# A change to a kernel

A Trainium2 kernel in Tile for eight cores. Each change is traced through the code before it is run; then its result is given, and at the end why.

## The inputs

From the reference program:

~~~python
D_MODEL = 1024
BATCH = 1
SEQ = 2048
DEPTH = 1
CHUNK = 64
D_MIX = D_MODEL
M_WIDTH = D_MIX // 2
M_HEADS = 4
M_HEAD_DIM = M_WIDTH // M_HEADS
M_CONV = 4
F_WIDTH = D_MIX // 4
F_HEADS = 4
F_HEAD_DIM = F_WIDTH // F_HEADS
Q_BLOCK = 128
C_WIDTH = D_MIX - M_WIDTH - F_WIDTH
C_GROUPS = 4
C_KERNEL = 31
RMS_EPS = 1e-6
LN_EPS = 1e-5
IN_WIDTHS = (M_WIDTH, M_WIDTH, M_WIDTH, M_WIDTH, M_WIDTH, M_HEADS, M_HEADS,
             F_WIDTH, F_WIDTH, F_WIDTH, F_WIDTH, F_HEADS,
             C_WIDTH, C_WIDTH, C_WIDTH)
D_IN = 5 * M_WIDTH + 2 * M_HEADS + 4 * F_WIDTH + F_HEADS + 3 * C_WIDTH
kernel_name = "hybrid_mlstm_fox_conformer_adaln"
_first_inputs = setup_float32
_narrow_inputs = setup_float32
~~~

The reference program's inputs, by name, type and shape, before any split over the cores:

~~~text
x: bfloat16 [1, 2048, 1024]
c: bfloat16 [1, 1024]
norm_g: bfloat16 [1, 1024]
w_ada: bfloat16 [1, 1024, 3072]
b_ada: bfloat16 [1, 3072]
w_in: bfloat16 [1, 1024, 4364]
b_in: bfloat16 [1, 4364]
m_conv_w: bfloat16 [1, 4, 1024]
m_conv_b: bfloat16 [1, 1024]
m_hn_g: bfloat16 [1, 512]
c_dw_w: bfloat16 [1, 31, 256]
c_dw_b: bfloat16 [1, 256]
c_ln_g: bfloat16 [1, 256]
c_ln_b: bfloat16 [1, 256]
w_out: bfloat16 [1, 1024, 1024]
final_g: bfloat16 [1024]
~~~

## The kernel

This version passes the check below. Parts that the changes do not touch are left out, as marked.

~~~python
import math
from concourse import mybir
import concourse.bass as bass
from concourse.libnrt import ArmIdentity
from concourse.kernels.custom_comms.operand import get_peer_info
AF = mybir.ActivationFunctionType
ALU = mybir.AluOpType
AX = mybir.AxisListType
BF = mybir.dt.bfloat16
F32 = mybir.dt.float32
NEG = -1.0e30
GROUPS = [list(range(8))]
def input_shard_spec():
    ax = ("core_a", "core_b", "hbm")
    return {"w_ada": (None, None, ax), "b_ada": (None, ax)}
def kernel(tc, ins, outs):
    nc = tc.nc
    V, S, P, T = nc.vector, nc.scalar, nc.gpsimd, nc.tensor
    pid = nc.partition_id()
    hf = pid % 2
    hd = pid // 2
    x, w_in, b_in = ins["x"][0], ins["w_in"][0], ins["b_in"]
# ... lines 23 to 29 left out
    with ExitStack() as es:
# ... lines 31 to 33 left out
        dram = es.enter_context(tc.tile_pool(name="dr", bufs=1, space=bass.MemoryType.DRAM))
        def sb(shape, dt, name, **kw):
            return pool.tile(shape, dt, name=name, **kw)
        def psA(name, dt=F32, shape=None):
            return pA.tile(shape or ([128, 512] if dt == F32 else [128, 1024]), dt, name=name, tag="A")
        def psB(name, shape=None):
            return pB.tile(shape or [128, 2, 512], F32, name=name, tag="B")
# ... lines 41 to 54 left out
        def ldx(b, j):
            nc.sync.dma_start(
                out=xs[:, b * 4 + 2 * j:b * 4 + 2 * j + 2, :],
                in_=x[ds(off[b] + j * 256, 256), :].rearrange("(j p) f -> p j f", p=128))
        def ldw(dst, c0, n, w, j):
            for i in range(j):
                with nc.allow_non_contiguous_dma(reason="weight columns"):
                    nc.sync.dma_start(out=dst[:, :, i * w:(i + 1) * w],
                                      in_=w_in.rearrange("(k p) n -> p k n", p=128)[:, :, ds(hd * w + (c0 + i * n), w)])
# ... lines 64 to 66 left out
        NB = 4364
# ... lines 68 to 87 left out
        dw2 = sb([31, 2, 64], BF, "dw2")
        def pick(dst, c0, n, w, j, row=None):
            V.tensor_copy(dst.rearrange("p (j w) -> p j w", w=w),
                          (rowt if row is None else row)[:, c0:c0 + n * j].rearrange("p (j n) -> p j n", n=n)[:, :, ds(hd * w, w)])
        def picks():
            pick(brow[:, 0:384], 1024, 512, 128, 3)
# ... lines 94 to 119 left out
        P.affine_select(out=triu[:], in_=onesF[:], compare_op=ALU.is_ge, fill=0.0, base=0,
                        pattern=[[1, 128]], channel_multiplier=-1)
# ... lines 122 to 127 left out
        P.affine_select(out=mq[:], in_=zer[:], compare_op=ALU.is_ge, fill=NEG, base=0,
                        pattern=[[-1, 128]], channel_multiplier=1)
        P.affine_select(out=mk[:], in_=zer[:], compare_op=ALU.is_ge, fill=NEG, base=0,
                        pattern=[[1, 128]], channel_multiplier=-1)
# ... lines 132 to 152 left out
        def rsqrt(dst, src, eps, w, p=128):
            P.tensor_scalar(out=dst, in0=src, scalar1=eps, scalar2=None, op0=ALU.add)
            P.tensor_tensor(dst, dst, mhalf[0:p, :].to_broadcast([p, w]), ALU.pow)
        es.enter_context(tc.manual_schedule(engines={mybir.EngineType.PE, mybir.EngineType.DVE,
# ... lines 157 to 163 left out
        cs = sb([128, 8], BF, "cs")
        V.scalar_tensor_tensor(out=cs[:], in0=cth[:], scalar=1.0, in1=C1[:, 0:8], op0=ALU.add, op1=ALU.mult)
        ss = sb([128, 9], F32, "ss")
        rr = sb([128, 9], F32, "rr")
# ... lines 168 to 174 left out
        def sumsq(i, src, n):
            if i % 2 == 0:
                S.activation(junk[0:n, :], src, AF.Square, accum_out=ss[0:n, i:i + 1])
            else:
                V.scalar_tensor_tensor(out=junk2[0:n, :], in0=src, scalar=1.0, in1=src, op0=ALU.mult, op1=ALU.mult,
                                       accum_out=ss[0:n, i:i + 1])
        def apply_r(i, src, dst, n):
            V.tensor_scalar(out=dst, in0=src, scalar1=rr[0:n, i:i + 1], scalar2=32.0, op0=ALU.mult, op1=ALU.mult)
        def tposes(b):
            for k2 in range(4):
# ... lines 185 to 190 left out
                for kk in range(2):
                    k = 2 * k2 + kk
                    if kk == 0:
                        V.tensor_scalar(out=hT[:, k, b, :], in0=tp[:, kk * 512:kk * 512 + 512], scalar1=scl[:, k:k + 1],
                                        scalar2=sft[:, k:k + 1], op0=ALU.mult, op1=ALU.add)
                    else:
                        S.activation(hT[:, k, b, :], tp[:, kk * 512:kk * 512 + 512], AF.Identity,
                                     bias=sft[:, k:k + 1], scale=scl[:, k:k + 1])
        def norm_s(b, p2):
            i0 = 4 * b + 2 * p2
            for i in (i0, i0 + 1):
                sumsq(i, xs[:, i, :], 128)
            rsqrt(rr[:, i0:i0 + 2], ss[:, i0:i0 + 2], 1024e-6, 2)
        def norm_a(b, p2):
            i0 = 4 * b + 2 * p2
            for i in (i0, i0 + 1):
                apply_r(i, xs[:, i, :], xn[:, i, :], 128)
        KR = 68
# ... lines 209 to 217 left out
        def foxproj(b):
            fp = psA("fp")
            for k in range(8):
                T.matmul(fp[:], lhsT=Wfq[:, k, :], rhs=hT[:, k, b, :], start=(k == 0), stop=(k == 7))
            gv = psA("gv")
            for r in range(4):
                o = gv[:, r * 67:r * 67 + 67]
                for k in range(8):
                    T.matmul(o, lhsT=hT[:, k, b, r * 128:r * 128 + 128], rhs=Wfg[:, k, :], start=(k == 0), stop=False)
                T.matmul(o, lhsT=onesr[:, 0:128], rhs=brow[:, 448:515], start=False, stop=True)
            return fp, gv
        def foxevac(b, fp, gv):
            gv3 = gv[:, 0:268].rearrange("p (r c) -> p r c", r=4)
            V.tensor_copy(Gl[:, 4 * b:4 * b + 4, :], gv3[:, :, 64:67])
            S.activation(KVl[b * 64:b * 64 + 64, 0:512], fp[64:128, :], AF.Identity, bias=C2[64:128, 2:3])
            V.tensor_scalar(out=Qa[0:64, b * 512:(b + 1) * 512], in0=fp[0:64, :], scalar1=C2[0:64, 2:3], scalar2=0.125,
                            op0=ALU.add, op1=ALU.mult)
            S.copy(KVl[:, 512 + b * 256:768 + b * 256].rearrange("p (r c) -> p r c", r=4), gv3[:, :, 0:64])
        mps = psA("mps")
        for j in range(3):
# ... lines 238 to 243 left out
        modl = sb([128, 3], F32, "modl")
        V.scalar_tensor_tensor(out=modl[:], in0=mps[:, 0:3], scalar=0.5, in1=C1[:, 16:19], op0=ALU.mult, op1=ALU.add)
        V.tensor_copy(Wfq[0:1, 0, 0:1], modl[0:1, 0:1])
        ldw(Wfq, 2568, 256, 64, 2)
# ... lines 248 to 268 left out
        scl = sb([128, 8], F32, "scl")
        V.scalar_tensor_tensor(out=scl[:], in0=modf[:, 8:16], scalar=1.0, in1=C1[:, 8:16], op0=ALU.add, op1=ALU.mult)
        sft = modf[:, 0:8]
        gcp = sb([128, 8], F32, "gcp")
# ... lines 273 to 285 left out
        hbm = sb([128, 2], F32, "hbm")
        V.tensor_scalar(out=hbm[:], in0=C2[:, 18:20], scalar1=0.5, scalar2=None, op0=ALU.mult)
        V.tensor_copy(C2[:, 32:63], ps[:, 32:63])
        c2 = lambda i: C2[:, i:i + 1]
        hb = sb([128, 4], F32, "hb")
        V.tensor_scalar(out=hb[:, 0:3], in0=C2[:, 7:10], scalar1=0.5, scalar2=None, op0=ALU.mult)
        V.tensor_scalar(out=hb[:, 3:4], in0=C2[:, 5:6], scalar1=0.5, scalar2=None, op0=ALU.mult)
        hb4 = sb([128, 1], F32, "hb4")
        V.tensor_scalar(out=hb4[:], in0=C2[:, 4:5], scalar1=0.5, scalar2=None, op0=ALU.mult)
        norm_s(1, 0)
        norm_s(1, 1)
# ... lines 297 to 307 left out
        for k in range(8):
            V.tensor_scalar(out=hTh[:, k, :], in0=tp[:, k * 64:k * 64 + 64], scalar1=scl[:, k:k + 1],
                            scalar2=sft[:, k:k + 1], op0=ALU.mult, op1=ALU.add)
        fpx = foxproj(1)
        foxevac(1, *fpx)
# ... lines 313 to 334 left out
        gdr = dram.tile([1, 1024], F32, name="gdr")
# ... lines 336 to 342 left out
        base = ((0, 512), (1536, 1024))
        def wol():
            V.tensor_copy(Wo[:, :, 0:1], KVa[:, :, 0:1])
            nc.sync.dma_start(out=Wo[:, 0:8:2, :], in_=w_out[0:512, :].rearrange("(h p) n -> p h n", p=128))
            nc.sync.dma_start(out=Wo[0:64, 1:8:2, :], in_=w_out[512:768, :].rearrange("(h p) n -> p h n", p=64))
            nc.sync.dma_start(out=Wo[64:128, 1:8:2, :], in_=w_out[768:1024, :].rearrange("(h p) n -> p h n", p=64))
            nc.sync.dma_start(out=fg[:], in_=ins["final_g"].rearrange("(o n) -> o n", o=1).to_broadcast([128, 1024]))
            for s in range(2):
                for h in range(2):
                    nc.sync.dma_start(out=xr[h * 64:h * 64 + 64, s, :], in_=x[ds(pid * 64 + base[s][h], 64), :])
        raws = [sb([128, 2, 544], BF, "raw%d" % i) for i in range(2)]
        qS, kS = [sb([128, 2, 512], BF, "act%d" % i) for i in range(2)]
        Vm = sb([128, 8, 129], BF, "Vm")
        P.memset(Vm[:, :, 128:129], 1.0)
        def kproj(i):
            raw = raws[i]
            for b in range(2):
                qp = psA("qp")
                for k in range(8):
                    T.matmul(qp[:], lhsT=Wqk[:, k, i * 128:i * 128 + 128], rhs=hT[:, k, b, :], start=(k == 0), stop=(k == 7))
                    if k == 3:
                        yield
                yield
                S.activation(raw[:, b, 32:544], qp[:], AF.Identity, bias=c2(i))
            hp = psA("hp")
            for k in range(8):
                T.matmul(hp[:, 0:64], lhsT=Wqk[:, k, i * 128:i * 128 + 128], rhs=hTh[:, k, :], start=(k == 0), stop=(k == 7))
            yield
            V.tensor_scalar(out=raw[:, 0, 0:32], in0=hp[:, 0:32], scalar1=c2(i), scalar2=hfc, op0=ALU.add, op1=ALU.mult)
            V.tensor_scalar(out=raw[:, 1, 0:32], in0=hp[:, 32:64], scalar1=c2(i), scalar2=None, op0=ALU.add)
        def cpg(i):
            raw, act = raws[i], (qS, kS)[i]
            for b in range(2):
                cp = psA("cp")
                for j in range(4):
                    T.matmul(cp[:], lhsT=dqk[:, 4 * i + j, :], rhs=raw[:, b, 29 + j:541 + j], start=(j == 0), stop=(j == 3))
                th = sb([128, 512], BF, "th%d%d" % (i, b), tag="th%d" % b)
                yield
                tb_ = sb([128, 512], BF, "tb%d%d" % (i, b), tag="tb%d" % b)
                S.activation(th[:], cp[:], AF.Tanh, scale=0.5, bias=hbm[:, i:i + 1])
                S.activation(tb_[:], cp[:], AF.Identity, bias=c2(18 + i))
                V.scalar_tensor_tensor(out=act[:, b, :], in0=th[:], scalar=1.0, in1=tb_[:], op0=ALU.add, op1=ALU.mult)
        gs = {}
        Sel = sb([16, 8], F32, "Sel")
        V.tensor_copy(Sel[:, 0:4], identF[0:16, ds(hf * 4, 4)])
        V.tensor_copy(Sel[:, 4:8], identF[0:16, ds(12 - hf * 4, 4)])
        SelB = sb([96, 8], BF, "SelB")
        V.memset(SelB[:], 0.0)
        for g3 in range(3):
            V.tensor_copy(SelB[32 * g3:32 * g3 + 16, :], Sel[:])
        ngS = sb([96, 128], BF, "ngS")
        V.memset(ngS[:], 0.0)
        ngr = sb([16, 128], F32, "ngr")
        ngm = sb([16, 128], BF, "ngm")
        hneg = sb([128, 2], F32, "hneg")
        V.tensor_scalar(out=hneg[:], in0=hsel[:, 0:2], scalar1=1.0, scalar2=1e30, op0=ALU.subtract, op1=ALU.mult)
        def gatesf():
            GP = sb([128, 2, 8, 3], F32, "GP")
# ... lines 401 to 404 left out
            XF = X3[:, 1:3, :].rearrange("p g c -> p (g c)")
            ga = sb([128, 32], F32, "ga")
            gb = sb([128, 32], F32, "gb")
            lf = sb([128, 32], F32, "lf")
            V.scalar_tensor_tensor(out=ga[:], in0=XF, scalar=-1.0, in1=XF, op0=ALU.mult, op1=ALU.min)
            S.preload_act_table_set("natural_log_exp_and_others")
            S.activation(gb[:], ga[:], AF.Exp)
            S.activation(gb[:], gb[:], AF.Ln, bias=1.0)
            S.preload_act_table_set("exp_and_others")
            V.scalar_tensor_tensor(out=lf[:], in0=XF, scalar=0.0, in1=gb[:], op0=ALU.min, op1=ALU.subtract)
            yield
            gps = psA("gps")
            T.matmul(gps[:, 0:32], lhsT=triu[:], rhs=lf[:], start=True, stop=True)
            T.matmul(gps[:, 32:64], lhsT=onesF[:], rhs=lf[:], start=True, stop=True)
            yield
            cin = sb([128, 2, 16], F32, "cin")
            for i in range(2):
                V.tensor_tensor_scan(cin[:, i, :], onesF[:, 0:16], gps[:, 32 + 16 * i:48 + 16 * i], 0.0, ALU.mult, ALU.add)
            cinf = cin[:].rearrange("p a b -> p (a b)")
            V.tensor_tensor(cinf, cinf, gps[:, 32:64], ALU.subtract)
            ARR = sb([128, 4, 16], F32, "ARR")
            AC = sb([128, 64], F32, "AC")
            V.memset(AC[:], 0.0)
            V.tensor_tensor(ARR[:, 1, :], cin[:, 0, :], gps[:, 0:16], ALU.add)
            V.tensor_tensor(AC[:, 32:48], cin[:, 1, :], gps[:, 16:32], ALU.add)
            V.tensor_tensor(ARR[:, 0, :], X3[:, 0, :], ARR[:, 1, :], ALU.subtract)
            V.tensor_copy(AC[:, 0:16], ARR[:, 0, :])
            yield
            aps = psA("aps")
            T.matmul(aps[0:64, 0:128], lhsT=AC[:], rhs=identF[:], start=True, stop=True)
            yield
            Lc = sb([16, 128], F32, "Lc")
            V.tensor_tensor_scan(Lc[:], onesF[0:16, :], aps[0:16, 0:128], 0.0, ALU.mult, ALU.max)
            cmD = sb([16, 16], F32, "cmD")
            V.tensor_scalar(out=cmD[:], in0=identF[0:16, 0:16], scalar1=Lc[:, 127:128], scalar2=None, op0=ALU.mult)
            ckF = sb([48, 128], F32, "ckF")
            CK = sb([48, 3, 128], BF, "CK")
            k_ = slice(32, 48)
            V.tensor_scalar(out=ckF[k_, :], in0=aps[32:48, 0:128], scalar1=-1.0, scalar2=None, op0=ALU.mult)
            V.tensor_copy(CK[k_, 0, :], ckF[k_, :])
            V.tensor_tensor(ckF[k_, :], ckF[k_, :], CK[k_, 0, :], ALU.subtract)
            V.tensor_copy(CK[k_, 1, :], ckF[k_, :])
            V.tensor_tensor(CK[k_, 2, :], ckF[k_, :], CK[k_, 1, :], ALU.subtract)
            ckd = dram.tile([3, 2048], BF, name="ckd")
            nc.sync.dma_start(out=ckd[:].rearrange("r (c t) -> c r t", c=16), in_=CK[k_, :, :])
            nc.sync.dma_start(out=K0[64:67, :], in_=ckd[:, 0:512])
            nc.sync.dma_start(out=K4[64:67, :], in_=ckd[:, ds(512 - hf * 512, 1024)])
            nc.sync.dma_start(out=Ko[64:67, 0:512], in_=ckd[:, ds(hf * 512, 512)])
            nc.sync.dma_start(out=Ko[64:67, 512:1024], in_=ckd[:, ds(1536 - hf * 512, 512)])
            yield
            T.matmul(aps[:, 128:144], lhsT=onesF[0:16, :], rhs=cmD[:], start=True, stop=True)
            yield
            GB = sb([128, 17], F32, "GB")
            V.memset(GB[:, 0:1], 0.0)
            V.tensor_tensor_scan(GB[:, 1:17], onesF[:, 0:16], aps[:, 128:144], 0.0, ALU.mult, ALU.max)
            V.tensor_tensor(cmD[:], GB[0:16, 0:16], identF[0:16, 0:16], ALU.mult)
            Pc = sb([16, 1], F32, "Pc")
            V.tensor_reduce(out=Pc[:], in_=cmD[:], op=ALU.add, axis=AX.X)
            ng = sb([16, 128], F32, "ng")
            V.tensor_scalar(out=ng[:], in0=Lc[:], scalar1=Pc[:], scalar2=-1.0, op0=ALU.max, op1=ALU.mult)
            V.tensor_copy(ngS[0:16, :], ng[:])
            V.tensor_tensor(ngr[:], ng[:], ngS[0:16, :], ALU.subtract)
            V.tensor_copy(ngm[:], ngr[:])
            V.tensor_tensor(ngS[64:80, :], ngr[:], ngm[:], ALU.subtract)
            V.tensor_copy(ngS[32:48, :], ngm[:])
            V.tensor_copy(ARR[:, 2, :], GB[:, 0:16])
            V.tensor_copy(ARR[:, 3, :], GB[:, 1:17])
            LOC = sb([128, 4, 8], F32, "LOC")
            V.tensor_copy(LOC[:, :, 0:4], ARR[:, :, ds(hf * 4, 4)])
            V.tensor_copy(LOC[:, :, 4:8], ARR[:, :, ds(12 - hf * 4, 4)])
            aL, bL, GpL, GeL = (LOC[:, i, :] for i in range(4))
            yield
            ngB = psB("ngB")
            for j in range(8):
                T.matmul(ngB[:, j // 4, (j % 4) * 128:(j % 4) * 128 + 128], lhsT=SelB[:, j:j + 1].to_broadcast([96, 128]),
                         rhs=ngS[:], start=True, stop=True)
            T.matmul(aps[:, 144:152], lhsT=ng[:], rhs=Sel[:], start=True, stop=True)
            ngM = psB("ngM")
            for j in range(8):
                src = ngM[:, j // 4, (j % 4) * 128:(j % 4) * 128 + 128]
                T.matmul(src, lhsT=SelB[:, j:j + 1].to_broadcast([96, 128]), rhs=ngS[:], start=True, stop=False)
                T.matmul(src, lhsT=ident[:], rhs=mk[:], start=False, stop=True)
            yield
            EX = sb([128, 40], F32, "EX")
            EXo = sb([128, 40], F32, "EXo")
            V.tensor_tensor(EX[:, 0:8], aps[:, 144:152], bL, ALU.subtract)
            V.tensor_scalar(out=EX[:, 0:8], in0=EX[:, 0:8], scalar1=80.0, scalar2=None, op0=ALU.min)
            V.tensor_tensor(EX[:, 8:16], aL, GeL, ALU.subtract)
            V.tensor_scalar(out=EX[:, 8:16], in0=EX[:, 8:16], scalar1=lnc[:], scalar2=None, op0=ALU.add)
            V.tensor_tensor(EX[:, 16:24], GpL, GeL, ALU.subtract)
            for b in range(2):
                V.tensor_scalar(out=EX[:, 24 + 4 * b:28 + 4 * b], in0=GpL[:, 4 * b:4 * b + 4], scalar1=GpL[:, 4 * b:4 * b + 1],
                                scalar2=-1.0, op0=ALU.subtract, op1=ALU.mult)
            V.tensor_scalar(out=EX[:, 32:35], in0=GB[:, 4:13:4], scalar1=GpL[:, 4:5], scalar2=0.0,
                            op0=ALU.subtract, op1=ALU.min)
            S.activation(EXo[:, 0:35], EX[:, 0:35], AF.Exp)
            V.tensor_tensor(EXo[:, 34:35], EXo[:, 34:35], nhf, ALU.mult)
# ... lines 502 to 504 left out
            aLc = sb([128, 8], F32, "aLc")
            V.tensor_scalar(out=aLc[:], in0=aL, scalar1=lnc[:], scalar2=None, op0=ALU.add)
            for j in range(8):
                src = ngB[:, j // 4, (j % 4) * 128:(j % 4) * 128 + 128]
                S.activation(Et[:, j, :], src, AF.Exp, bias=GpL[:, j:j + 1])
            for j in range(8):
                src = ngM[:, j // 4, (j % 4) * 128:(j % 4) * 128 + 128]
                S.activation(Dm[:, j, :], src, AF.Exp, bias=aLc[:, j:j + 1])
            gs.update(em=em, ws=ws, dec=dec, kap=kap, cco=cco, Dm=Dm, Et=Et)
        Kw = sb([128, 8, 128], BF, "Kw")
# ... lines 515 to 517 left out
        def statesf():
# ... lines 519 to 522 left out
                    T.transpose(kt[:, j * 128:j * 128 + 128], kS[:, b, j * 128:j * 128 + 128], ident[:])
                kts.append(kt)
            for b in range(2):
                for j in range(4):
                    c = 4 * b + j
                    if True:
                        S.activation(Kw[:, c, :], kts[b][:, j * 128:j * 128 + 128], AF.Identity, scale=gs['ws'][:, c:c + 1])
            yield
            for b in range(2):
                wp = psB("wp")
                for j in range(4):
                    T.matmul(wp[:, j // 2, (j % 2) * 129:(j % 2) * 129 + 129], lhsT=Kw[:, 4 * b + j, :], rhs=Vm[:, 4 * b + j, :],
                             start=True, stop=True)
                S.copy(Wst[:, 4 * b:4 * b + 4, :].rearrange("p (a c) d -> p a (c d)", a=2), wp[:, :, 0:258])
            yield
            for j in range(1, 4):
                for b in range(2):
                    prev = Wst[:, 4 * b, :] if j == 1 else Cl[:, 4 * b + j, :]
                    dst = Cl[:, 4 * b + j + 1, :] if j < 3 else Ul[:, b, :]
                    V.scalar_tensor_tensor(out=dst, in0=prev, scalar=gs['dec'][:, 4 * b + j:4 * b + j + 1],
                                           in1=Wst[:, 4 * b + j, :], op0=ALU.mult, op1=ALU.add)
        Ua = sb([128, 8, 258], BF, "Ua", tag="rB")
        def uag():
            with tc.collective(replica_groups=GROUPS, shared_outs=[Ua[:]], sems=1) as cc:
                (recv,) = cc.sems
                inc = cc.remote_dma_broadcast_einops(Ua[:], Ul[:].rearrange("p a b -> p (a b)"), remote_sem=recv,
                                                     repeat="R p f -> S p R f")
                cc.wait_inc(recv, inc, acquire=[Ua[:]])
        V0 = sb([128, 4, 65], BF, "V0")
        V4 = sb([128, 8, 65], BF, "V4")
        Vo = sb([128, 8, 65], BF, "Vo")
        for t in (V0, V4, Vo):
            P.memset(t[:, :, 64:65], 1.0)
        def prep():
            flat = KVa[:].rearrange("p r f -> p (r f)")
            P.tensor_copy(K0[0:64, :], flat[0:64, ds(hd * 2048, 512)])
            P.tensor_copy(K4[0:64, 0:512], flat[0:64, ds(hd * 2048 + 1024 - hf * 1024, 512)])
            P.tensor_scalar(out=K4[0:64, 512:1024], in0=flat[64:128, ds(hd * 2048 + 1024, 512)], scalar1=nhf[64:128, :],
                            scalar2=None, op0=ALU.mult)
            V.scalar_tensor_tensor(out=K4[0:64, 512:1024], in0=flat[0:64, ds(hd * 2048 + 1024, 512)], scalar=hfc[0:64, :],
                                   in1=K4[0:64, 512:1024], op0=ALU.mult, op1=ALU.add)
            P.tensor_copy(Vo[:, :, 0:64], KVl[:, 512:1024].rearrange("p (c d) -> p c d", c=8))
            P.tensor_copy(V0[:, :, 0:64], flat[:, ds(hd * 2048 + 512, 256)].rearrange("p (c d) -> p c d", c=4))
            P.tensor_copy(V4[:, 0:4, 0:64], flat[:, ds(hd * 2048 + 1024 - hf * 1024 + 512, 256)].rearrange("p (c d) -> p c d", c=4))
            P.tensor_copy(V4[:, 4:8, 0:64], flat[:, ds(hd * 2048 + 1792 - hf * 256, 256)].rearrange("p (c d) -> p c d", c=4))
        def pass1():
            mx = sb([128, 3, 4], F32, "mx")
            mcol = sb([128, 2, 4], F32, "mcol")
            mx2 = sb([128, 4, 2], F32, "mx2")
            for i in range(4):
                qi = slice(i * 128, i * 128 + 128)
                n = (i + 1) * 128
                mp1 = psB("mp1", [128, 1024])
                T.matmul(mp1[:, 0:512], lhsT=Qx[0:67, qi], rhs=K0[0:67, :], start=True, stop=True)
                T.matmul(mp1[:, 512:512 + n], lhsT=Qa[0:67, qi], rhs=Ko[0:67, 0:n], start=True, stop=False)
                T.matmul(mp1[:, 512 + n - 128:512 + n], lhsT=ident[:], rhs=mq[:], start=False, stop=True)
                yield
                V.reduce_max(mx[:, 0, i:i + 1], mp1[:, 0:512], axis=AX.X)
                V.reduce_max(mx[:, 1, i:i + 1], mp1[:, 512:512 + n], axis=AX.X)
            for i in range(4):
                qi = slice(512 + i * 128, 512 + i * 128 + 128)
                n = (i + 1) * 128
                mp1 = psB("mp1", [128, 1024])
                for j in range(2):
                    T.matmul(mp1[:, j * 512:j * 512 + 512], lhsT=Qa[0:67, qi], rhs=K4[0:67, j * 512:j * 512 + 512], start=True, stop=True)
                mp2 = psA("mp2")
                T.matmul(mp2[:, 0:n], lhsT=Qa[0:67, qi], rhs=Ko[0:67, 512:512 + n], start=True, stop=False)
                T.matmul(mp2[:, n - 128:n], lhsT=ident[:], rhs=mq[:], start=False, stop=True)
                yield
                V.reduce_max(mx2[:, i, 0:1], mp1[:], axis=AX.X)
                V.reduce_max(mx2[:, i, 1:2], mp2[:, 0:n], axis=AX.X)
            V.tensor_reduce(out=mx[:, 2, :], in_=mx2[:], op=ALU.max, axis=AX.X)
            for b in range(2):
                V.scalar_tensor_tensor(out=mcol[:, b, :], in0=mx[:, 0, :], scalar=hneg[:, b:b + 1], in1=mx[:, 1 + b, :],
                                       op0=ALU.add, op1=ALU.max)
            mh = sb([128, 8], BF, "mh")
            V.tensor_scalar(out=mh[:], in0=mcol[:].rearrange("p a b -> p (a b)"), scalar1=-1.0, scalar2=None, op0=ALU.mult)
            yield
            mt = psA("mt", BF)
            T.transpose(mt[0:8, 0:128], mh[:], ident[:])
            mts = sb([8, 128], BF, "mts")
            V.tensor_copy(mts[:], mt[0:8, 0:128])
            mdr = dram.tile([1, 1024], BF, name="mdr")
            nc.sync.dma_start(out=mdr[:].rearrange("r (c t) -> (r c) t", t=128), in_=mts[:])
            nc.sync.dma_start(out=Qa[67:68, :], in_=mdr[:])
            nc.sync.dma_start(out=Qx[67:68, :], in_=mdr[:, ds(512 - hf * 512, 512)])
        def wof():
            for k in range(8):
                P.tensor_tensor(Wo[:, k, :], Wo[:, k, :], gB[:], ALU.mult)
                yield
        def cproj(i, halo):
            cp = psA("ccp")
            for k in range(8):
                for b in range(2):
                    T.matmul(cp[b * 64:b * 64 + 64, 0:512], lhsT=Wc[:, k, i * 64:i * 64 + 64], rhs=hT[:, k, b, :],
                             start=(k == 0), stop=(k == 7))
                if k == 3:
                    yield
            hp = None
            if halo:
                hp = psA("chp")
                for k in range(8):
                    for b in range(2):
                        T.matmul(hp[b * 64:b * 64 + 64, 0:32], lhsT=Wc[:, k, i * 64:i * 64 + 64],
                                 rhs=hTh[:, k, b * 32:b * 32 + 32], start=(k == 0), stop=(k == 7))
            return cp, hp
        czs = sb([128, 512], BF, "czs")
        def czf():
            zp, _ = yield from cproj(2, False)
            yield
            thz = sb([128, 512], BF, "thz")
            zb = sb([128, 512], BF, "zb")
            S.activation(thz[:], zp[:], AF.Tanh, scale=0.5, bias=hb[:, 3:4])
            S.activation(zb[:], zp[:], AF.Identity, bias=c2(5))
            V.scalar_tensor_tensor(out=czs[:], in0=thz[:], scalar=1.0, in1=zb[:], op0=ALU.add, op1=ALU.mult)
        def convf():
            sg = sb([128, 544], BF, "sg")
            u = sb([128, 544], BF, "u")
            gp, gh = yield from cproj(1, True)
            yield
            S.activation(sg[:, 32:544], gp[:], AF.Tanh, scale=0.5, bias=hb4[:])
            S.activation(sg[:, 0:32], gh[:, 0:32], AF.Tanh, scale=0.5, bias=hb4[:])
            ap_, ah = yield from cproj(0, True)
            yield
            V.tensor_scalar(out=sg[:], in0=sg[:], scalar1=1.0, scalar2=0.5, op0=ALU.add, op1=ALU.mult)
            V.scalar_tensor_tensor(out=u[:, 0:32], in0=ah[:, 0:32], scalar=c2(3), in1=sg[:, 0:32], op0=ALU.add, op1=ALU.mult)
            V.tensor_scalar(out=u[:, 0:32], in0=u[:, 0:32], scalar1=hmc, scalar2=None, op0=ALU.mult)
            V.scalar_tensor_tensor(out=u[:, 32:544], in0=ap_[:], scalar=c2(3), in1=sg[:, 32:544], op0=ALU.add, op1=ALU.mult)
            u2 = [sb([128, 544], BF, "u2%d" % b) for b in range(2)]
            for b in range(2):
                V.memset(u2[b][64:128, 543:544], 0.0)
                P.tensor_copy(u2[b][0:64, :], u[64 * b:64 * b + 64, :])
                P.tensor_copy(u2[b][64:128, 0:543], u[64 * b:64 * b + 64, 1:544])
            yield
            vp = psA("vp")
            for p in range(16):
                for b in range(2):
                    T.matmul(vp[b * 64:b * 64 + 64, :], lhsT=dcv[:, p, :], rhs=u2[b][:, 2 + 2 * p:514 + 2 * p],
                             start=(p == 0), stop=(p == 15))
                if p % 8 == 7:
                    yield
            uc = sb([128, 512], BF, "uc")
            S.activation(uc[:], vp[:], AF.Identity, bias=c2(6))
            yield
            ut = psA("ut", BF)
            for j in range(4):
                T.transpose(ut[:, j * 128:j * 128 + 128], uc[:, j * 128:j * 128 + 128], ident[:])
            cst = sb([128, 8, 6], F32, "cst")
            cmv = sb([128, 8, 2], F32, "cmv")
            crs = sb([128, 8], F32, "crs")
            xv = sb([128, 512], BF, "xv")
            for j in range(8):
                V.bn_stats(cst[:, j, :], ut[:, j * 64:j * 64 + 64])
            for j in range(8):
# ... lines 677 to 686 left out
            th2 = sb([128, 512], BF, "th2")
            S.activation(th2[:], vt[:, 0:512], AF.Tanh, bias=hb[:, 1:2], scale=hb[:, 0:1])
            sv = sb([128, 512], BF, "sv")
            V.tensor_scalar(out=sv[:], in0=vt[:, 0:512], scalar1=c2(7), scalar2=c2(8), op0=ALU.mult, op1=ALU.add)
            yield
            V.scalar_tensor_tensor(out=sv[:], in0=th2[:], scalar=1.0, in1=sv[:], op0=ALU.add, op1=ALU.mult)
            for b in range(2):
                h_ = slice(b * 64, b * 64 + 64)
                V.scalar_tensor_tensor(out=ysend[b][64:128, :, 1, :], in0=sv[h_, :].rearrange("p (s t) -> p s t", s=8),
                                       scalar=0.25, in1=czs[h_, :].rearrange("p (s t) -> p s t", s=8),
                                       op0=ALU.mult, op1=ALU.mult)
        tho = sb([128, 8, 320], BF, "tho")
        zz = sb([128, 8, 192], BF, "zz")
        zs, fzs = zz[:, :, 0:128], zz[:, :, 128:192]
        def vrows():
            for b in range(2):
                rp = psA("rv")
                for r in range(4):
                    o = rp[:, r * 128:r * 128 + 128]
                    for k in range(8):
                        T.matmul(o, lhsT=hT[:, k, b, r * 128:r * 128 + 128], rhs=Wr[:, k, 0:128], start=(k == 0), stop=False)
                    T.matmul(o, lhsT=onesr[:, 0:128], rhs=brow[:, 0:128], start=False, stop=True)
                    if r == 1:
                        yield
                yield
                S.copy(Vm[:, 4 * b:4 * b + 4, 0:128], rp[:].rearrange("p (r d) -> p r d", r=4))
        def ozrows():
            for rt in range(8):
                b, c0 = rt // 4, (rt % 4) * 128
                rp = psA("rp")
                for k in range(8):
                    T.matmul(rp[:, 0:320], lhsT=hT[:, k, b, c0:c0 + 128], rhs=Wr[:, k, 128:448], start=(k == 0), stop=False)
                T.matmul(rp[:, 0:320], lhsT=onesr[:, 0:128], rhs=brow[:, 128:448], start=False, stop=True)
                yield
                S.activation(tho[:, rt, :], rp[:, 0:320], AF.Tanh, scale=0.5)
                V.scalar_tensor_tensor(out=zz[:, rt, :], in0=tho[:, rt, 128:320], scalar=1.0, in1=rp[:, 128:320],
                                       op0=ALU.add, op1=ALU.mult)
                if rt % 4 == 3:
                    V.tensor_scalar(out=tho[:, rt - 3:rt + 1, 0:128], in0=tho[:, rt - 3:rt + 1, 0:128], scalar1=1.0,
                                    scalar2=None, op0=ALU.add)
        Cb = sb([128, 8, 129], BF, "Cb")
        qs = sb([128, 2, 512], BF, "qs", tag="jk")
        Pm = sb([128, 8, 128], BF, "Pm", tag="jm")
        den = sb([128, 8, 1], F32, "den")
        ho = sb([128, 8, 128], F32, "ho", tag="rA")
        st = sb([128, 8, 6], F32, "st")
        mv = sb([128, 8, 2], F32, "mv")
        rst = sb([128, 8], F32, "rst")
        nmr = sb([128, 8], F32, "nmr")
        ym = sb([128, 8, 128], BF, "ym")
        car = sb([128, 2, 129], F32, "car")
        def cbf(b):
            for j in range(4):
                c = 4 * b + j
                if j == 0:
                    V.tensor_copy(Cb[:, c, :], car[:, b, :])
                else:
                    loc = Wst[:, c - 1, :] if j == 1 else Cl[:, c, :]
                    V.scalar_tensor_tensor(out=Cb[:, c, :], in0=car[:, b, :], scalar=gs['kap'][:, c:c + 1], in1=loc,
                                           op0=ALU.mult, op1=ALU.add)
        def carf():
            UA, UB = Ua[:, ds(hd * 2, 1), :], Ua[:, ds(hd * 2 + 1, 1), :]
# ... lines 749 to 751 left out
            U = [Up[:, 0, 0:129], Up[:, 1, 0:129], Up[:, 1, 129:258]]
            V.tensor_scalar(out=car[:, 0, :], in0=U[0], scalar1=hfc, scalar2=None, op0=ALU.mult)
            V.tensor_scalar(out=car[:, 1, :], in0=U[0], scalar1=gs['cco'][:, 0:1], scalar2=None, op0=ALU.mult)
            for i in range(1, 3):
                V.scalar_tensor_tensor(out=car[:, 1, :], in0=U[i], scalar=gs['cco'][:, i:i + 1], in1=car[:, 1, :],
                                       op0=ALU.mult, op1=ALU.add)
            cbf(0)
            cbf(1)
        def qsf():
            P.tensor_tensor(qs[:].rearrange("p a b -> p (a b)"), qS[:].rearrange("p a b -> p (a b)"),
                            gs['Et'][:].rearrange("p a b -> p (a b)"), ALU.mult)
        def mlstm(b):
# ... lines 764 to 771 left out
            for j in range(4):
                c = 4 * b + j
                o = np_[:, j // 2, (j % 2) * 129:(j % 2) * 129 + 129]
                T.matmul(o, lhsT=Pm[:, c, :], rhs=Vm[:, c, :], start=True, stop=False)
                T.matmul(o, lhsT=qs[:, b, j * 128:j * 128 + 128], rhs=Cb[:, c, :], start=False, stop=True)
            yield
            dsl = den[:, 4 * b:4 * b + 4, 0]
# ... lines 779 to 782 left out
            V.tensor_tensor(dsl, dd[:], gs['em'][:, 4 * b:4 * b + 4], ALU.max)
            V.tensor_scalar(out=dsl, in0=dsl, scalar1=2.0, scalar2=None, op0=ALU.mult)
            V.reciprocal(dsl, dsl)
            for j in range(4):
# ... lines 787 to 799 left out
            for j in range(4):
                c = 4 * b + j
                S.activation(ho[:, c, :], ho[:, c, :], AF.Identity, bias=nmr[:, c:c + 1], scale=rst[:, c:c + 1])
            V.tensor_tensor(ym[:, 4 * b:4 * b + 4, :], ho[:, 4 * b:4 * b + 4, :], zs[:, 4 * b:4 * b + 4, :], ALU.mult)
            yield
            yt = psA("yt", BF)
            for j in range(4):
                T.transpose(yt[:, j * 128:j * 128 + 128], ym[:, 4 * b + j, :], ident[:])
            S.activation(ysend[b][:, :, 0, :], yt[:, 0:512].rearrange("p (s t) -> p s t", s=8), AF.Identity,
                         scale=hb[:, 2:3])
        PTa = sb([128, 8, 512], BF, "PTa", tag="t1")
        PTb = sb([128, 12, 512], BF, "PTb", tag="xn")
        def diag(PT, b, t0, j2):
            e = psB("ed")
            for jj in range(2):
                j = 2 * j2 + jj
                q0 = b * 512 + j * 128
                n = 512 - j * 128
                T.matmul(e[:, jj, 0:n], lhsT=Ko[:, q0:q0 + 128], rhs=Qa[:, q0:q0 + n], start=True, stop=False)
                T.matmul(e[:, jj, 0:128], lhsT=ident[:], rhs=mk[:], start=False, stop=True)
            for jj in range(2):
                j = 2 * j2 + jj
                n = 512 - j * 128
                S.activation(PT[:, t0 + j, j * 128:512], e[:, jj, 0:n], AF.Exp)
        def full(PT, K, Q, t0, j2):
            e = psB("ef")
            for jj in range(2):
                j = 2 * j2 + jj
                T.matmul(e[:, jj, :], lhsT=K[:, j * 128:j * 128 + 128], rhs=Q, start=True, stop=True)
            S.activation(PT[:, t0 + 2 * j2:t0 + 2 * j2 + 2, :].rearrange("p a b -> p (a b)"),
                         e[:].rearrange("p a b -> p (a b)"), AF.Exp)
        OX = sb([128, 260], F32, "OX")
# ... lines 832 to 867 left out
        def finish(b, op):
            O = sb([128, 4, 65], F32, "O%d" % b)
            V.scalar_tensor_tensor(out=O[:].rearrange("p a b -> p (a b)"), in0=OX[:], scalar=hsel[:, b:b + 1],
                                   in1=op[:, 0:260], op0=ALU.mult, op1=ALU.add)
            rl = sb([128, 4, 1], F32, "rl%d" % b)
            V.tensor_scalar(out=rl[:], in0=O[:, :, 64:65], scalar1=2.0, scalar2=None, op0=ALU.mult)
            V.reciprocal(rl[:], rl[:])
            yf = sb([128, 4, 64], BF, "yf%d" % b)
# ... lines 876 to 883 left out
        def stage(b):
# ... lines 885 to 904 left out
            rsqrt(zss[:, 1:2], zss[:, 0:1], 1024e-6, 1)
            V.tensor_scalar(out=zss[:, 1:2], in0=zss[:, 1:2], scalar1=32.0, scalar2=None, op0=ALU.mult)
            ol = sb([128, 1024], BF, "ol%d" % b)
            V.scalar_tensor_tensor(out=ol[:], in0=zf, scalar=zss[:, 1:2], in1=fg[:], op0=ALU.mult, op1=ALU.mult)
            oa = sb([128, 8, 1024], BF, "oa%d" % b, tag=("hT", "xn")[b])
            with tc.collective(replica_groups=GROUPS, shared_outs=[oa[:]], sems=1, stream="out%d" % b) as cc:
                (recv,) = cc.sems
                for arm in tc.SwitchCoreId([mybir.EngineType.Pool, mybir.EngineType.SP], n=128):
                    r = arm.logical % 8
                    root = phys[arm.logical - r]
                    if r == 0:
# ... lines 916 to 919 left out
                        for h in range(2):
                            nc.sync.dma_start(out=out[base[b][h]:base[b][h] + 64, :], in_=ol[h * 64:h * 64 + 64, :])
                            nc.sync.dma_start(
                                out=out[base[b][h] + 64:base[b][h] + 512, :].rearrange("(s p) n -> p s n", p=64),
                                in_=oa[h * 64:h * 64 + 64, 1:8, :])
                    else:
                        to = get_peer_info(arm.pa, root)
                        cc.remote_dma(oa[:, r, :], ol[:], remote_sem=recv, pid=to.peer_pid,
                                      routing_id=to.peer_routing_id, dma_engine_mask=to.peer_dma_mask)
        phys = {a.logical: a.pa for a in (ArmIdentity(k, n=128) for k in range(128))}
        ET = mybir.EngineType
        G, ST, P1, CV, F0, F1, M0, M1 = gatesf(), statesf(), pass1(), convf(), fox0(), fox1(), mlstm(0), mlstm(1)
        Z0, Z1 = stage(0), stage(1)
        def run(seq):
            for t in seq.split():
                g = gens[t.rstrip("*")]
                if callable(g):
                    g()
                elif t.endswith("*"):
                    for _ in g:
                        pass
                else:
                    next(g, None)
        gens = dict(K=kproj(1), Q=kproj(0), k=cpg(1), q=cpg(0), V=vrows(), O=ozrows(), z=czf(),
                    G=G, ST=ST, P=P1, C=CV, F0=F0, F1=F1, M0=M0, M1=M1, Z0=Z0, Z1=Z1, prep=prep, qs=qsf,
                    uag=uag, W=wof(), wol=wol, car=carf)
        run("K K K K G C G G C K C G G C K Q G G Q Q prep G G C wol")
        run("Q P P V P V k P k V V P V k* ST P P ST P ST ST* Q P* Q q q q* W W W C uag qs C W W W z z")
        run("F0 z C O F0 C O car F0 M0 O F0 O C F0 O M0 F0 C F0 M0 C F1 M1 F0* F1 O W W C F1 O M0 M1 F1 O* M1 F1 M0* C*")
        run("Z0 F1 M1 F1 M1 Z0 F1 M1* F1* Z1 Z0* Z1*")
~~~

## The check

Each version is built for the chip and then run in the instruction-level simulator with its race detector on. The run must end, and the outputs must be finite and agree with the reference within bounds. A version can fail by a data race, a semaphore race, a deadlock, NaN or inf, wrong values, a read of memory that it has not written, or a refusal by the build. The simulator fills memory that was never written with NaN and refuses most reads of bytes that still belong to an earlier tile. Tile gives a tile its slot at its first write; tiles of one tag take their slots in the order in which the code first writes them, while other ready work may be reordered; a deadlock over slots is found when the kernel is built.

## Change 1, to the kernel above

~~~diff
--- before.py
+++ after.py
@@ -362,26 +362,32 @@
                     T.matmul(qp[:], lhsT=Wqk[:, k, i * 128:i * 128 + 128], rhs=hT[:, k, b, :], start=(k == 0), stop=(k == 7))
                     if k == 3:
                         yield
-                yield
-                S.activation(raw[:, b, 32:544], qp[:], AF.Identity, bias=c2(i))
+                if i == 1 and b == 0:
+                    S.activation(raw[:, b, 32:544], qp[:], AF.Identity, bias=c2(i))
+                else:
+                    V.tensor_scalar(out=raw[:, b, 32:544], in0=qp[:], scalar1=c2(i), scalar2=None, op0=ALU.add)
+                yield
             hp = psA("hp")
             for k in range(8):
                 T.matmul(hp[:, 0:64], lhsT=Wqk[:, k, i * 128:i * 128 + 128], rhs=hTh[:, k, :], start=(k == 0), stop=(k == 7))
-            yield
             V.tensor_scalar(out=raw[:, 0, 0:32], in0=hp[:, 0:32], scalar1=c2(i), scalar2=hfc, op0=ALU.add, op1=ALU.mult)
             V.tensor_scalar(out=raw[:, 1, 0:32], in0=hp[:, 32:64], scalar1=c2(i), scalar2=None, op0=ALU.add)
         def cpg(i):
             raw, act = raws[i], (qS, kS)[i]
+            tt = []
             for b in range(2):
                 cp = psA("cp")
                 for j in range(4):
                     T.matmul(cp[:], lhsT=dqk[:, 4 * i + j, :], rhs=raw[:, b, 29 + j:541 + j], start=(j == 0), stop=(j == 3))
                 th = sb([128, 512], BF, "th%d%d" % (i, b), tag="th%d" % b)
-                yield
                 tb_ = sb([128, 512], BF, "tb%d%d" % (i, b), tag="tb%d" % b)
                 S.activation(th[:], cp[:], AF.Tanh, scale=0.5, bias=hbm[:, i:i + 1])
                 S.activation(tb_[:], cp[:], AF.Identity, bias=c2(18 + i))
-                V.scalar_tensor_tensor(out=act[:, b, :], in0=th[:], scalar=1.0, in1=tb_[:], op0=ALU.add, op1=ALU.mult)
+                tt.append((th, tb_))
+                yield
+            for b in range(2):
+                V.scalar_tensor_tensor(out=act[:, b, :], in0=tt[b][0][:], scalar=1.0, in1=tt[b][1][:], op0=ALU.add,
+                                       op1=ALU.mult)
         gs = {}
         Sel = sb([16, 8], F32, "Sel")
         V.tensor_copy(Sel[:, 0:4], identF[0:16, ds(hf * 4, 4)])
@@ -416,7 +422,6 @@
             gps = psA("gps")
             T.matmul(gps[:, 0:32], lhsT=triu[:], rhs=lf[:], start=True, stop=True)
             T.matmul(gps[:, 32:64], lhsT=onesF[:], rhs=lf[:], start=True, stop=True)
-            yield
             cin = sb([128, 2, 16], F32, "cin")
             for i in range(2):
                 V.tensor_tensor_scan(cin[:, i, :], onesF[:, 0:16], gps[:, 32 + 16 * i:48 + 16 * i], 0.0, ALU.mult, ALU.add)
@@ -432,7 +437,6 @@
             yield
             aps = psA("aps")
             T.matmul(aps[0:64, 0:128], lhsT=AC[:], rhs=identF[:], start=True, stop=True)
-            yield
             Lc = sb([16, 128], F32, "Lc")
             V.tensor_tensor_scan(Lc[:], onesF[0:16, :], aps[0:16, 0:128], 0.0, ALU.mult, ALU.max)
             cmD = sb([16, 16], F32, "cmD")
@@ -453,7 +457,6 @@
             nc.sync.dma_start(out=Ko[64:67, 512:1024], in_=ckd[:, ds(1536 - hf * 512, 512)])
             yield
             T.matmul(aps[:, 128:144], lhsT=onesF[0:16, :], rhs=cmD[:], start=True, stop=True)
-            yield
             GB = sb([128, 17], F32, "GB")
             V.memset(GB[:, 0:1], 0.0)
             V.tensor_tensor_scan(GB[:, 1:17], onesF[:, 0:16], aps[:, 128:144], 0.0, ALU.mult, ALU.max)
@@ -484,7 +487,6 @@
                 src = ngM[:, j // 4, (j % 4) * 128:(j % 4) * 128 + 128]
                 T.matmul(src, lhsT=SelB[:, j:j + 1].to_broadcast([96, 128]), rhs=ngS[:], start=True, stop=False)
                 T.matmul(src, lhsT=ident[:], rhs=mk[:], start=False, stop=True)
-            yield
             EX = sb([128, 40], F32, "EX")
             EXo = sb([128, 40], F32, "EXo")
             V.tensor_tensor(EX[:, 0:8], aps[:, 144:152], bL, ALU.subtract)
@@ -534,7 +536,8 @@
                     T.matmul(wp[:, j // 2, (j % 2) * 129:(j % 2) * 129 + 129], lhsT=Kw[:, 4 * b + j, :], rhs=Vm[:, 4 * b + j, :],
                              start=True, stop=True)
                 S.copy(Wst[:, 4 * b:4 * b + 4, :].rearrange("p (a c) d -> p a (c d)", a=2), wp[:, :, 0:258])
-            yield
+            if True:
+                yield
             for j in range(1, 4):
                 for b in range(2):
                     prev = Wst[:, 4 * b, :] if j == 1 else Cl[:, 4 * b + j, :]
@@ -576,9 +579,9 @@
                 T.matmul(mp1[:, 0:512], lhsT=Qx[0:67, qi], rhs=K0[0:67, :], start=True, stop=True)
                 T.matmul(mp1[:, 512:512 + n], lhsT=Qa[0:67, qi], rhs=Ko[0:67, 0:n], start=True, stop=False)
                 T.matmul(mp1[:, 512 + n - 128:512 + n], lhsT=ident[:], rhs=mq[:], start=False, stop=True)
-                yield
                 V.reduce_max(mx[:, 0, i:i + 1], mp1[:, 0:512], axis=AX.X)
                 V.reduce_max(mx[:, 1, i:i + 1], mp1[:, 512:512 + n], axis=AX.X)
+                yield
             for i in range(4):
                 qi = slice(512 + i * 128, 512 + i * 128 + 128)
                 n = (i + 1) * 128
@@ -588,9 +591,10 @@
                 mp2 = psA("mp2")
                 T.matmul(mp2[:, 0:n], lhsT=Qa[0:67, qi], rhs=Ko[0:67, 512:512 + n], start=True, stop=False)
                 T.matmul(mp2[:, n - 128:n], lhsT=ident[:], rhs=mq[:], start=False, stop=True)
-                yield
                 V.reduce_max(mx2[:, i, 0:1], mp1[:], axis=AX.X)
                 V.reduce_max(mx2[:, i, 1:2], mp2[:, 0:n], axis=AX.X)
+                if i < 3:
+                    yield
             V.tensor_reduce(out=mx[:, 2, :], in_=mx2[:], op=ALU.max, axis=AX.X)
             for b in range(2):
                 V.scalar_tensor_tensor(out=mcol[:, b, :], in0=mx[:, 0, :], scalar=hneg[:, b:b + 1], in1=mx[:, 1 + b, :],
@@ -629,7 +633,6 @@
         czs = sb([128, 512], BF, "czs")
         def czf():
             zp, _ = yield from cproj(2, False)
-            yield
             thz = sb([128, 512], BF, "thz")
             zb = sb([128, 512], BF, "zb")
             S.activation(thz[:], zp[:], AF.Tanh, scale=0.5, bias=hb[:, 3:4])
@@ -639,9 +642,9 @@
             sg = sb([128, 544], BF, "sg")
             u = sb([128, 544], BF, "u")
             gp, gh = yield from cproj(1, True)
-            yield
             S.activation(sg[:, 32:544], gp[:], AF.Tanh, scale=0.5, bias=hb4[:])
             S.activation(sg[:, 0:32], gh[:, 0:32], AF.Tanh, scale=0.5, bias=hb4[:])
+            yield
             ap_, ah = yield from cproj(0, True)
             yield
             V.tensor_scalar(out=sg[:], in0=sg[:], scalar1=1.0, scalar2=0.5, op0=ALU.add, op1=ALU.mult)
@@ -659,7 +662,7 @@
                 for b in range(2):
                     T.matmul(vp[b * 64:b * 64 + 64, :], lhsT=dcv[:, p, :], rhs=u2[b][:, 2 + 2 * p:514 + 2 * p],
                              start=(p == 0), stop=(p == 15))
-                if p % 8 == 7:
+                if p == 7:
                     yield
             uc = sb([128, 512], BF, "uc")
             S.activation(uc[:], vp[:], AF.Identity, bias=c2(6))
@@ -708,8 +711,8 @@
                     T.matmul(o, lhsT=onesr[:, 0:128], rhs=brow[:, 0:128], start=False, stop=True)
                     if r == 1:
                         yield
-                yield
                 S.copy(Vm[:, 4 * b:4 * b + 4, 0:128], rp[:].rearrange("p (r d) -> p r d", r=4))
+                yield
         def ozrows():
             for rt in range(8):
                 b, c0 = rt // 4, (rt % 4) * 128
@@ -717,13 +720,13 @@
                 for k in range(8):
                     T.matmul(rp[:, 0:320], lhsT=hT[:, k, b, c0:c0 + 128], rhs=Wr[:, k, 128:448], start=(k == 0), stop=False)
                 T.matmul(rp[:, 0:320], lhsT=onesr[:, 0:128], rhs=brow[:, 128:448], start=False, stop=True)
-                yield
                 S.activation(tho[:, rt, :], rp[:, 0:320], AF.Tanh, scale=0.5)
                 V.scalar_tensor_tensor(out=zz[:, rt, :], in0=tho[:, rt, 128:320], scalar=1.0, in1=rp[:, 128:320],
                                        op0=ALU.add, op1=ALU.mult)
                 if rt % 4 == 3:
                     V.tensor_scalar(out=tho[:, rt - 3:rt + 1, 0:128], in0=tho[:, rt - 3:rt + 1, 0:128], scalar1=1.0,
                                     scalar2=None, op0=ALU.add)
+                yield
         Cb = sb([128, 8, 129], BF, "Cb")
         qs = sb([128, 2, 512], BF, "qs", tag="jk")
         Pm = sb([128, 8, 128], BF, "Pm", tag="jm")
@@ -943,7 +946,7 @@
         gens = dict(K=kproj(1), Q=kproj(0), k=cpg(1), q=cpg(0), V=vrows(), O=ozrows(), z=czf(),
                     G=G, ST=ST, P=P1, C=CV, F0=F0, F1=F1, M0=M0, M1=M1, Z0=Z0, Z1=Z1, prep=prep, qs=qsf,
                     uag=uag, W=wof(), wol=wol, car=carf)
-        run("K K K K G C G G C K C G G C K Q G G Q Q prep G G C wol")
-        run("Q P P V P V k P k V V P V k* ST P P ST P ST ST* Q P* Q q q q* W W W C uag qs C W W W z z")
-        run("F0 z C O F0 C O car F0 M0 O F0 O C F0 O M0 F0 C F0 M0 C F1 M1 F0* F1 O W W C F1 O M0 M1 F1 O* M1 F1 M0* C*")
-        run("Z0 F1 M1 F1 M1 Z0 F1 M1* F1* Z1 Z0* Z1*")
+        run("K K G K K K C G C k G k prep G C C Q k* G Q C Q")
+        run("V V wol P Q Q* P V V P q P q P ST P ST P P* q* P* M0 M1 C ST* uag qs W W W C W W W car")
+        run("F0 F0 O F0 F0 O C O F0 O F0 C M0 O M0 F1 F1 O C F1 M0 F1 O C* F1 M0* F1 F0* O* Z0")
+        run("W W F1 z z* M1 Z0 M1 F1* M1* Z1 Z0* Z1*")
~~~

### Trace

1. Hunks, in order.
- kproj: V now evacuates `qp` except at i=1, b=0; the evacuation and the `hp` evacuation come before the yield. Touches raws, tag A.
- cpg: `th`/`tb_` are written before the yield; the products into `act` are deferred to the end.
- gatesf: four yields are removed (gps, aps, the second aps matmul, ngM).
- statesf: `if True: yield`, no effect.
- pass1: the reduces move before the yield; the last yield of loop two is dropped.
- czf: one yield is removed. It writes `czs`.
- convf: the yield moves behind `sg`; the yield at p == 15 is dropped.
- vrows, ozrows: evacuation before the yield.
- run strings: the order of all pieces changes.

2. kproj(1) now has two yields per b, four in all, and a fifth call does `hp`. Line 1 holds `K K G K K K`, five K, all before the first `k`. So `raw[:, b, 29 + j:541 + j]` has columns 0:32 from the fifth call and 32:544 from calls 2 and 4. kproj(0) gets Q three times in line 1, then `Q Q*` in line 2, before the first `q`. Both closed by `yield`/`Q*` counts. The new V evacuation reads one PSUM tensor and a [128,1] scalar and writes BF to SBUF; the Trainium skill's PSUM page allows a VectorE read of PSUM of any dtype, with at most one PSUM tensor input.

3. cpg: calls `k k k*` are b=0, b=1, then both products. `th0`/`th1` and `tb0`/`tb1` are separate tags, so both pairs are alive together. Does i=0 reuse a tag too soon? Its first `q` is in line 2, after `k*` in line 1 has read i=1's tiles. Closed by that order.

4. gatesf shows four yields now, so five calls finish it; a yield in lines left out could make six. Line 1 has six G. `gs.update` thus precedes `ST` for any single hidden yield. In line 1 the A-tag tiles alive at the fullest point are `aps`, `ap_`, `ah` (after the fourth C) and `qp` (first Q): four banks. Does the pool hold four? The old order reached `hp`, `ap_`, `ah`, `aps` together if the gate pieces fall as the nine old G calls suggest, so four agrees with it; the pool size itself is left out.

5. pass1: the first loop has four yields, the second three, and one stands before `mt`. Line 2 has seven P, then `P*`. P5, P6, P7 take i=0,1,2; `P*` takes i=3, `mh` and `mt`. `mcol` reads `mx[:, 2, :]` after the reduce of `mx2`. All four rows of `mx2` are written by then. The second `P*` finds nothing left.

6. vrows: four V calls, each second one evacuates. The fourth writes `Vm[:, 4:8, 0:128]` and yields. `ST` comes after `V V`, so `wp` reads a full `Vm`. `k*` has written both halves of `kS`. ozrows: O1 to O4 come in line 3 before the first later `M0`, giving rows 0 to 3 of `zz` and the added `tho`; `O*` does row 7 before line 4's M1. Closed.

7. `M0 M1` now stand before `uag qs` and `car`. The printed matmuls read `qs` and `Cb`, both written later in the trace order. Whether the first call stops short of them depends on a yield in mlstm lines 764 to 771, which are left out. If a score tile stays unevacuated there, its bank is held across F0; this too is left out. No finding rests on it.

8. W: `wof` scales `Wo[:, k, :]` for k = 0..7. Line 2 has six W, line 4 two, so k=6,7 come after the first `Z0` of line 3. The reading of `Wo` is in stage lines left out; the second `Z0` follows both W. Undecided.

9. czf: where is it called? Old strings: `z z` ends line 2 and `z` is second in line 3. Its three calls matched the two yields (one in `cproj` at k == 3, one after it), so `czs` was complete early in line 3. With the second yield gone, two calls finish it. New strings: line 1 holds no z; line 2 holds none; line 3 holds only `Z0`, a different key; line 4 is `W W F1 z z* M1 Z0 ...`. So `czs` is written first in line 4, by `V.scalar_tensor_tensor(out=czs[:], ...)`.

10. Who reads `czs`, and when? convf ends with `ysend[b][64:128, :, 1, :]`, `in1=czs[h_, :]`, for b = 0 and 1. The string `C` maps to CV. C calls: five in line 1, two in line 2, two more in line 3, then `C*` in line 3. `C*` is `for _ in g: pass`, which runs convf to its end whatever the hidden yield count. So both reads, of partitions 0:64 and 64:128, are issued in line 3, and the sole printed writer follows in line 4.

11. Could something else write `czs` first? `czs = sb([128, 512], BF, "czs")` stands between convf's and wof's neighbours with no memset, and the only printed write is czf's. Could the scheduler move the write ahead? Dependences are taken from the order of tracing: a write traced after a read is a write-after-read and must stay behind it. The writer and the reader are both on V, one of the engines under `manual_schedule`. Tile gives a slot at the first write, so at the time of the read the tile has no bytes of its own. Nothing closes the suspicion.

12. Even past that, `Z0` in line 3 follows the spoiled `ysend[0]`, and `czf` in line 4 cannot repair what was already computed.

13. Weighing: steps 7 and 8 are open on lines left out. Steps 9 to 11 are certain on every schedule: convf's last products read `czs` before any write. Forecast: a read of never-written memory, with a refusal or a blocked build over the unslotted tile as the less likely forms, and NaN if the read were let through.

Verdict before the run: it reads memory that it has not written, or goes out of bounds (chance of passing: 3 in 100).

### Result

The version read memory that it had not written, or went out of bounds.

~~~text
concourse.bass_interp.WorkerFailure: Worker process crashed during simulation: 1 (exit code 1), 2 (exit code 1), 3 (exit code 1), 4 (exit code 1), 5 (exit code 1), 6 (exit code 1), 7 (exit code 1), 8 (exit code 1)
Worker 1 raised RuntimeError: Attempt to read data for sbuf tensor czs_623 (id: 94) accessed memory that's uninitialized
(The other workers' errors are in this exception's `raised`, and on stderr.)
~~~

## Trying a fix

Steps 9 to 11 hold the fault: `czs_623` is `czs`, read by convf under `C*` in line 3, while `z z*` waits in line 4. The moved `z` pieces set it off. Both must precede `C*`. `W W` behind `Z0` (step 8) likely repeats the slip.

~~~diff
--- before.py
+++ after.py
@@ -948,5 +948,5 @@
                     uag=uag, W=wof(), wol=wol, car=carf)
         run("K K G K K K C G C k G k prep G C C Q k* G Q C Q")
-        run("V V wol P Q Q* P V V P q P q P ST P ST P P* q* P* M0 M1 C ST* uag qs W W W C W W W car")
-        run("F0 F0 O F0 F0 O C O F0 O F0 C M0 O M0 F1 F1 O C F1 M0 F1 O C* F1 M0* F1 F0* O* Z0")
-        run("W W F1 z z* M1 Z0 M1 F1* M1* Z1 Z0* Z1*")
+        run("V V wol z z* P Q Q* P V V P q P q P ST P ST P P* q* P* M0 M1 C ST* uag qs W W W C W W W car")
+        run("F0 F0 O F0 F0 O C O F0 O F0 C M0 O M0 F1 F1 O C F1 M0 F1 O C* F1 M0* F1 F0* O* W W Z0")
+        run("F1 M1 Z0 M1 F1* M1* Z1 Z0* Z1*")
~~~

`z z*` finishes `czs` before `C*` reads it, with `Wc` and `hT` already used by convf. At its new place one `qp` is open in tag A, so `ccp` makes two banks. All eight `W` pieces now precede `Z0`, as before the change. The remaining risk is a second fault hidden by the first: `M0 M1` ahead of `qs` and `car`, or a bank they hold through line 3, both in left-out lines. Chance of passing: 80 in 100.

The patched version passed the check.

The run confirms the order for `czs`, in the simulator only, as the patched version was not run on a chip. Moving `z z*` cures the fault. Moving `W W` ahead of `Z0` rested on left-out lines, was not tested alone and probably adds more order than needed. The try puts the read under `C*` and asks only that `z z*` precede `C*`, which the printed lines alone do not settle. If `convf` had only its eight printed yields and none hidden, the ninth C call would read `czs`, and that would be the second plain C of line 3. `z z*` could stand elsewhere before the call that reads `czs`, as at the end of line 2 by the order of the tile alone. That place was not run, and the tag A banks that `M0 M1` may hold there rest on left-out lines.

## Why change 1 failed

For most reads, as for this one of `czs`, a tile must be written, in traced order, before it is read; the rule comes from the code and the message. Before the change, `z z` ended line 2 and the third `z` came early in line 3, ahead of `C*`. A chip would be harmed too: by the code, the product into `ysend` would use whatever bytes `czs` held, and the later write cannot mend it.

The trace in hindsight. The forecast was right; steps 9 to 11 decided it. Step 1 is false in that the `hp` evacuation comes "before the yield": the yield after the `hp` matmuls is deleted, and that evacuation follows the last yield of `kproj`. Step 4 is false at "Line 1 has six G": there are five, so one hidden yield in `gatesf` would leave it unfinished there. Step 10 is false at "two more in line 3": three plain C precede `C*`, ten in all. With eight printed yields in `convf`, the read still falls in line 3 whatever is hidden. Step 11 says "the tile has no bytes of its own", but the message calls memory of the tile uninitialized, so the build had placed it. Steps 4 and 7 rested on left-out lines. The patched version keeps those orders and passed, which settles them for the simulator. Step 8 stays open, since the patched version moves `W W` ahead of the first `Z0`. The refusal in step 13 did not come.

To carry over. When run strings reorder generators that share a tile, find, counting yields, the call that writes the bytes needed and each call that reads them, and check that every such read comes after the write. A draining `*` may be the call that reads, but an earlier plain call may be too.
